# A change to a kernel

A Trainium2 kernel in raw Bass. Each change is traced through the code before it is run; then its result is given, and at the end why.

## The inputs

From the reference program:

~~~python
D_MODEL = 2048
BATCH = 1
SEQ = 256
DEPTH = 2
CHUNK = 64
Q_BLOCK = 128
MLA_HEADS = 8
MLA_Q_RANK = 512
MLA_KV_RANK = 512
MLA_NOPE = 128
MLA_ROPE = 64
MLA_V = 128
ROPE_THETA = 10000.0
GLA_HEADS = 4
GLA_DK = 128
GLA_DV = 256
GLA_GATE_RANK = 16
GLA_GATE_NORM = 16.0
SGU_BLOCK = 128
SGU_DFF = 2 * D_MODEL
SGU_HALF = SGU_DFF // 2
SGU_GROUPS = 16
SGU_GROUP_DIM = SGU_HALF // SGU_GROUPS
N_EXPERTS = 16
N_GROUPS = 4
EXPERTS_PER_GROUP = N_EXPERTS // N_GROUPS
GROUP_SCORE_K = 2
TOP_K = 2
D_EXPERT = 512
ALPHA = (2.0 * DEPTH) ** 0.25
BETA = (8.0 * DEPTH) ** -0.25
EPS = 1e-6
N_EVEN = (DEPTH + 1) // 2
N_ODD = DEPTH // 2
EVEN_WIDTHS = (MLA_Q_RANK, MLA_KV_RANK, MLA_ROPE,
               GLA_HEADS * GLA_DK, GLA_HEADS * GLA_DK, GLA_HEADS * GLA_DV,
               GLA_GATE_RANK, GLA_HEADS * GLA_DV)
EVEN_SPLITS = tuple(int(c) for c in np.cumsum(EVEN_WIDTHS)[:-1])
EVEN_IN = int(sum(EVEN_WIDTHS))
MIX_WIDTH = MLA_HEADS * MLA_V + GLA_HEADS * GLA_DV
~~~

The reference program's inputs, by name, type and shape:

~~~text
x: float32 [1, 256, 2048]
positions: int32 [1, 256]
ev_w_in: float32 [1, 2048, 4176]
ev_q_norm: float32 [1, 512]
ev_kv_norm: float32 [1, 512]
ev_w_uq: float32 [1, 512, 8, 192]
ev_w_ukv: float32 [1, 512, 8, 256]
ev_w_gk2: float32 [1, 16, 512]
ev_b_gk2: float32 [1, 512]
ev_gla_norm: float32 [1, 256]
ev_w_out: float32 [1, 2048, 2048]
od_w_in: float32 [1, 2048, 4096]
od_sgu_ln_g: float32 [1, 2048]
od_sgu_ln_b: float32 [1, 2048]
od_w_s: float32 [1, 16, 128, 128]
od_b_s: float32 [1, 16, 128]
od_w_out: float32 [1, 2048, 2048]
ln_mix_g: float32 [2, 2048]
ln_mix_b: float32 [2, 2048]
ln_ffn_g: float32 [2, 2048]
ln_ffn_b: float32 [2, 2048]
router_w: float32 [2048, 16]
router_b: float32 [16]
moe_w_gate: float32 [2, 16, 2048, 512]
moe_w_up: float32 [2, 16, 2048, 512]
moe_w_down: float32 [2, 16, 512, 2048]
~~~

## The kernel

This version passes the check below. Parts that the changes do not touch are left out, as marked.

~~~python
from contextlib import ExitStack
import numpy as np
import concourse.bass as bass
from concourse import mybir
ALU = mybir.AluOpType
ACT = mybir.ActivationFunctionType
AX_X = mybir.AxisListType.X
F32 = mybir.dt.float32
F32R = mybir.dt.float32r
I32 = mybir.dt.int32
P = 128
D = 2048
SEQ = 256
TT = SEQ // P
KT = D // P
NB = 512
NBLK = D // NB
DEPTH = 2
# ... lines 19 to 27 left out
NEXP, NGRP, EPG, DEXP = 16, 4, 4, 512
CAP = 64
NQUAD = NEXP // 4
ROUNDS = SEQ // CAP
# ... lines 32 to 48 left out
SB_MOE0 = SB_OUT0 + NBLK
SB_IN1 = SB_MOE0 + 3 * NEXP
SB_OUT1 = SB_IN1 + 8
SB_MOE1 = SB_OUT1 + NBLK
# ... lines 53 to 63 left out
    seen, group, before = [0, 0, 0], [], []
    for sb in range(SB_END):
# ... lines 66 to 77 left out
        seen[g] += 1
    return group, before
GROUP, LANDED = ring()
# ... lines 81 to 88 stand in the diff
    return [2 * n + i % 2 for n in (range(4) if i < 2 else range(2 * ((i - 2) // 2), 2 * ((i - 2) // 2) + 2))]
def mix_bank(k):
    return (6, 4, 5, 7, 4, 5, 4, 5)[k]
def freed_by(sb):
    return max(k for k in range(sb) if GROUP[k] == GROUP[sb]
               or GROUP[sb] == 2 and not (SB_MOE0 <= k < SB_IN1 or k >= SB_MOE1))
def dense(sb):
    return sb if sb < SB_MOE0 else sb - 3 * NEXP
# ... lines 97 to 102 stand in the diff
OVER_DVE = ["ranked", "placed", "weight", "product"] + [(w, p) for p in range(2) for w in ("y", "sum")]
CONST = {}
_at = 0
# ... lines 106 to 156 left out
def build(nc, A, out):
    with ExitStack() as ctx:
        def sem(name):
            return ctx.enter_context(nc.semaphore(name))
        at = [0]
        def sb(name, shape, dt=F32, offset=None):
            size = 4 * int(np.prod(shape[1:]))
            if offset is None:
                offset = at[0]
                at[0] += (size + 31) // 32 * 32
            return nc.alloc_sbuf_tensor_at(name, shape, dt, offset=base + offset)
# ... lines 168 to 172 left out
        w_all = sb("w_all", [P, 12, 4 * NB], offset=0)
        X = sb("X", [P, TT, D])
# ... lines 175 to 178 left out
        rows = sb("rows", [P, NBLK, 2, NB])
# ... lines 180 to 188 left out
        small = sb("small", [P, 160])
        flag = sb("flag", [P, DEPTH], I32)
# ... lines 191 to 196 left out
        def cst(name, n=P):
            a, b = CONST[name]
            return const[0:n, a:b]
        ident = cst("ident")
# ... lines 201 to 242 left out
        o3 = [b_at]
        def moe_buf(name, shape, dt=F32):
            t = sb(name, shape, dt, offset=o3[0])
            o3[0] += (4 * int(np.prod(shape[1:])) + 31) // 32 * 32
            return t
# ... lines 248 to 252 left out
        hT = (hT_even, hT_odd)
        xg_x = moe_buf("xg_x", [P, KT, MORE])
        y_hi = moe_buf("y_hi", [P, 2, NB], F32R)
        y_lo = moe_buf("y_lo", [P, 2, NB], F32R)
# ... lines 257 to 262 stand in the diff
        rank = moe_buf("rank", [P, TT, NEXP])
        comb = moe_buf("comb", [P, TT, NEXP])
        rank_o = moe_buf("rank_o", [P, TT, NEXP])
        comb_o = moe_buf("comb_o", [P, TT, NEXP])
        number_of = moe_buf("number_of", [P, NEXP], I32)
        hot = moe_buf("hot", [P, 4, NEXP])
        cur = moe_buf("cur", [P, TT, 4])
        weight = moe_buf("weight", [P, 4, TT])
        logitsT = moe_buf("logitsT", [P, SEQ])
        mix = moe_buf("mix", [MIX, NB], F32R)
        fold_r = moe_buf("fold_r", [P, NEXP], F32R)
        o4 = [b_at]
        UV = over("UV", [P, TT, 2 * D], o4)
        U, V = UV[:, :, 0:D], UV[:, :, D:2 * D]
        ws = over("ws", [P, GROUPS, P], o4)
# ... lines 278 to 281 left out
        stats = small[:, 0:TT * 4 * 6].rearrange("p (a n s) -> p a n s", a=TT, n=4)
        meanvar = small[:, 48:52].rearrange("p (a s) -> p a s", a=TT)
        inv_var = small[:, 52:54]
# ... lines 285 to 290 stand in the diff
        x_in = sem("x_in")
        out_stored = sem("out_stored")
        t_filled, t_high, t_low = sem("t_filled"), sem("t_high"), sem("t_low")
        gemm_out_a, gemm_out_v = sem("gemm_out_a"), sem("gemm_out_v")
        rows_used = sem("rows_used")
        ln_recip, ln_root, ln_shift, ln_scaled, x_ready = (sem(n) for n in ("ln_recip", "ln_root", "ln_shift",
                                                                              "ln_scaled", "x_ready"))
        r_filled, r_out, logits_out = sem("r_filled"), sem("r_out"), sem("logits_out")
        att_filled, att_out_a, att_out_v = sem("att_filled"), sem("att_out_a"), sem("att_out_v")
        bias_in = sem("bias_in")
        trig_ready, trig_done = sem("trig_ready"), sem("trig_done")
# ... lines 302 to 308 left out
        logits_done, sigm_done, sel_ready, rank_done, counted, rank_ready, flag_ready = (sem(n) for n in (
# ... lines 310 to 316 left out
        sgu_filled, sgu_out, wsT_copied, wsT_ready, v_ready, moe_over = (sem(n) for n in (
            "sgu_filled", "sgu_out", "wsT_copied", "wsT_ready", "v_ready", "moe_over"))
        chain_a, chain_v = sem("chain_a"), sem("chain_v")
        early_in = sem("early_in")
        landed = [[sem(f"landed{g}{j}") for j in range(4)] for g in range(3)]
        hi_done, lo_done_v, lo_done_p, used = sem("hi_done"), sem("lo_done_v"), sem("lo_done_p"), sem("used")
        lo_done_second = sem("lo_done_second")
        place_r_ready, twice_ready, ident_ready = (sem(n) for n in ("place_r_ready", "twice_ready", "ident_ready"))
        xg_fill, xg_out_a, xg_out_v = sem("xg_fill"), sem("xg_out_a"), sem("xg_out_v")
        gu_out, turned = sem("gu_out"), sem("turned")
# ... lines 327 to 332 stand in the diff
        def ge(eng, s, value):
            if not (isinstance(value, int) and value <= 0):
                eng.wait_ge(s, value)
        class Chain:
# ... lines 337 to 341 left out
            def wait(self):
                self.eng.wait_ge(self.s, self.n)
# ... lines 344 to 363 left out
        def moe_src(layer, e, part, j):
            return unit(A[("moe_w_gate_up", "moe_w_down")[part]][layer], e, j)
# ... lines 366 to 374 left out
        class Units:
# ... lines 376 to 380 left out
            def used(self, q, pos):
                return PER_QUAD * q + (4 * self.sb0 + self.index(q, pos) + 1)
# ... lines 383 to 387 left out
            def slot(self, q, pos):
                return self.ORDER[self.in_ring(q, pos) % 12]
            def landed(self, q, pos):
                if self.is_early(q, pos):
                    return early_in, 16 * (1 if self.sb0 == SB_MOE0 else 2)
                s, turns = self.slot(q, pos), self.in_ring(q, pos) // 12
                before = LANDED[self.sb0 + s // 4] - (1 if s >= 10 and self.sb0 == SB_MOE1 else 0)
                return landed[s // 4][s % 4], 16 * 4 * q + 16 * (before + turns + 1)
            def pair_freed(self, q, pos):
                return self.freed(q, pos + 1)
# ... lines 398 to 405 left out
            def weights(self, q, pos):
                if self.is_early(q, pos):
                    return early[:, self.index(q, pos) % 2, :].rearrange("p (c n) -> p c n", c=4)
                return w_all[:, self.slot(q, pos), :].rearrange("p (c n) -> p c n", c=4)
        block = ctx.enter_context(nc.Block())
        @block.sync
        def _(sp):
# ... lines 413 to 444 left out
            def stream(sb, w, b):
                for j in range(4):
                    moe = SB_MOE0 <= freed_by(sb) < SB_IN1
# ... lines 448 to 452 left out
            def experts(layer):
                U = Units(layer)
                number = {}
                def body(q, first, last):
# ... lines 457 to 461 left out
                    def fetch(pos, e, part, j):
                        at_e = 4 * q + e
# ... lines 464 to 468 left out
                        sp.wait_ge(used, U.pair_freed(q, pos))
                        s = U.slot(q, pos)
                        sp.dma_start(w_all[:, s:s + 2, :].rearrange("p u n -> p (u n)"),
                                     moe_src(layer, number[at_e] if layer and at_e >= 4 else at_e, part, j)) \
                            .then_inc(landed[s // 4][s % 4], 16)
# ... lines 474 to 476 left out
                    def down(pos, e):
                        for p in range(2):
# ... lines 479 to 488 stand in the diff
                many = sp.value_load(flag[0:1, layer:layer + 1])
                with sp.If(many > CAP):
                    sp.wait_ge(used, 4 * (SB_MOE0, SB_MOE1)[layer] + 12 * NEXP)
                    for r in range(1, ROUNDS):
                        with sp.Fori(0, NEXP) as e:
                            base = len(OVER_PE) * NEXP * (r - 1)
                            def two(before, src):
                                sp.wait_ge(over_pe[layer], len(OVER_PE) * e + (base + OVER_PE.index(before) + 1))
# ... lines 497 to 500 left out
                            for p in range(2):
                                two(("down", p - 1) if p else ("gu", 3), moe_src(layer, e, 1, p))
                    sp.wait_ge(over_pe[layer], len(OVER_PE) * NEXP * (ROUNDS - 1))
# ... lines 504 to 509 stand in the diff
            for b in range(NBLK):
                stream(SB_OUT1 + b, w_out1, b)
            moe(1)
            for k in range(TT * NBLK):
                n, a = k // TT, k % TT
                sp.wait_ge(x_ready, 3 * TT * NBLK + k + 1)
                sp.dma_start(out_v[:, a, n * NB:(n + 1) * NB], X[:, a, n * NB:(n + 1) * NB]).then_inc(out_stored, 16)
            sp.wait_ge(out_stored, 16 * TT * NBLK)
        @block.gpsimd
        def _(pool):
            def load_rows(g, b, n):
                if n:
                    pool.wait_ge(rows_used, n)
                for i, v in enumerate((g, b)):
                    pool.dma_start(rows[:, :, i, :], v.rearrange("o (n c) -> (o n) c", n=NBLK).partition_broadcast(P)) \
                        .then_inc(rows_in, 16)
            def load_mix(layer):
                pool.dma_start(mix_rows[:, :], A["mix_rows"][layer]).then_inc(mix_in, 16)
            def low_parts(sb, js=range(4)):
                for j in js:
                    pool.wait_ge(hi_done, 4 * dense(sb) + j + 1)
# ... lines 531 to 543 stand in the diff
                             (rbias[:], A["router_b"].rearrange("(o e) -> o e", o=1).partition_broadcast(P)),
                             (gains[:, 0, :], A["ev_q_norm"][0].rearrange("(t p) -> p t", t=4)),
                             (gains[:, 1, :], A["ev_kv_norm"][0].rearrange("(t p) -> p t", t=4)),
                             (gnorm[:], A["ev_gla_norm"].partition_broadcast(P)),
                             (posi[:], pos_v), (gb[:], A["mix_gb"][0])):
# ... lines 549 to 555 stand in the diff
            low_parts(SB_IN1, (0, 2, 3))
            load_rows(A["od_sgu_ln_g"], A["od_sgu_ln_b"], 1)
            pool.wait_ge(moe_over, 1)
            pool.dma_start(ws[:], A["od_w_s"][0].rearrange("g i j -> i g j")).then_inc(ws_in, 16)
# ... lines 560 to 566 stand in the diff
                pe.matmul(dst, hi_l, hi_r, start=start, stop=False)
                pe.matmul(dst, hi_l, lo_r, start=False, stop=False)
                return pe.matmul(dst, lo_l, hi_r, start=False, stop=stop)
# ... lines 570 to 895 left out
            halves = [slice(0, CAP), slice(CAP, 2 * CAP)]
            def experts(layer):
                U = Units(layer)
                pe.wait_ge(place_r_ready, NQUAD * layer + 1)
                gather(NQUAD * layer, 4, range(4))
                def body(q, first, last):
                    Q = NQUAD * layer + q
# ... lines 903 to 910 left out
                    def four_units(pos, j):
# ... lines 912 to 916 left out
                        ins.then_inc(used, 4)
                    def slots(e):
                        ge(pe, gu_out, 4 * Q + e + (0 if first and not e else 1))
                        if e == 0:
                            pe.wait_ge(twice_ready, Q + 1)
                        for a in range(TT):
# ... lines 923 to 928 stand in the diff
                        ge(pe, acc_done, 8 * (E - 1))
                        for c in range(4):
                            for h in range(2):
                                ins = pe.matmul(bank[6 + h][:, c * CAP:(c + 1) * CAP], gu_s[halves[h], c * P:(c + 1) * P],
                                                const[halves[h], halves[h]], start=True, stop=True)
                        if is_wide(layer, q, e):
                            for c in range(4):
# ... lines 936 to 959 stand in the diff
                        for j in range(4):
                            if e == 0:
                                for s in (xg_out_a, xg_out_v):
                                    pe.wait_ge(s, outs(Q) + (8 if wide else j + 1))
                            two_units(pos + 2 * j, bank[0],
                                      lambda c: xg[:, 4 * j + c, e * CAP:(e + 1) * CAP], j == 0, j == 3, again=wide)
# ... lines 966 to 982 stand in the diff
                        for p in range(2):
                            pe.wait_ge(y_lo_done, 2 * E + p)
                            pe.wait_ge(*U.landed(q, pos + 2 * p))
                            for h in range(2):
# ... lines 987 to 989 left out
                                ins.then_inc(used, 1)
                            if p == 0:
                                pe.wait_ge(slots_out, E + 1)
# ... lines 993 to 996 left out
                    def first_sums(e, following):
                        if following is not None:
                            pe.wait_ge(h_done, 4 * Q + following + 1)
                        if not is_wide(layer, q, e):
                            pe.wait_ge(slots_out, 4 * Q + e + 1)
                            scatter(e, 0)
# ... lines 1003 to 1008 left out
                    def rest_of_rows(j):
                        if j == 1:
                            pe.wait_ge(mix_gained, NBLK * layer + 1)
# ... lines 1012 to 1017 left out
                    for e in range(4):
                        if e == 0 and first:
                            up_gate(0, 0, rest_of_gather)
# ... lines 1021 to 1026 stand in the diff
                        if e < 3:
                            first_sums(e - 1, e)
                    if not last:
                        pe.wait_ge(place_r_ready, Q + 2)
                        pe.wait_ge(slots_out, 4 * Q + 4)
                        if is_wide(layer, q, 4):
                            pe.wait_ge(twice_ready, Q + 2)
# ... lines 1034 to 1047 stand in the diff
                for r in range(1, ROUNDS):
                    with pe.Fori(0, NEXP) as e:
                        def after(s, steps, name):
# ... lines 1051 to 1097 left out
            def moe(layer):
                route_tokens(layer)
                experts(layer)
                pe.wait_ge(flag_ready, layer + 1)
                many = pe.value_load(flag[0:1, layer:layer + 1])
                with pe.If(many > CAP):
                    pe.wait_ge(acc_done, 8 * NEXP * (layer + 1))
                    overflow(layer)
# ... lines 1106 to 1141 left out
        def _(act):
# ... lines 1143 to 1316 left out
            def experts(layer):
                U = Units(layer)
                def body(q, first, last):
                    Q = NQUAD * layer + q
# ... lines 1321 to 1326 left out
                    def silu(e):
                        E = 4 * Q + e
                        act.wait_ge(turned, E + 1)
                        ge(act, h_done, E)
                        ins = act.activation(gsil[:, :, 0:CAP], bank[6][:, 0:4 * CAP].rearrange("p (c s) -> p c s", c=4),
                                             ACT.Silu)
                        if is_wide(layer, q, e):
                            ins = act.activation(gsil[:, :, CAP:ALL], bank[6][:, 4 * CAP:8 * CAP]
                                                 .rearrange("p (c s) -> p c s", c=4)[:, :, 0:MORE], ACT.Silu)
                        ins.then_inc(silu_done, 1)
                    def slots(e):
                        E = 4 * Q + e
                        act.wait_ge(slots_filled, E + 1)
                        ge(act, scat_fill, 8 * E - 8)
                        act.copy(placeT[:, e % 2, :], bank[1][:, 0:SEQ]).then_inc(slots_out, 1)
                    def y_out(pos, e, p):
                        act.wait_ge(used, U.used(q, pos + 2 * p + 1))
                        ge(act, scat_fill, 8 * (4 * Q + e) + (0 if is_wide(layer, q, e - 1) else 4 * p - 4))
                        act.copy(y_hi[:, p, :], bank[2 + p][:]).then_inc(y_hi_done, 1)
                    def down_wide(pos, e, following):
                        for p in range(2):
                            act.wait_ge(used, U.used(q, pos + 2 * p + 1))
                            act.wait_ge(scat_fill, 8 * (4 * Q + e) + 4 * p)
                            for h in range(2):
                                ins = act.copy(y_hi[0:ALL, h, :], bank[2 + h][0:ALL, :])
                            ins.then_inc(y_hi_done, 1)
                        silu(following)
# ... lines 1354 to 1363 stand in the diff
                            slots(0)
# ... lines 1365 to 1375 stand in the diff
                for r in range(1, ROUNDS):
                    with act.Fori(0, NEXP) as e:
                        def after(s, steps, name):
# ... lines 1379 to 1385 left out
                        act.copy(placeT[:, 0, :], bank[1][:, 0:SEQ]).then_inc(A_, 1)
# ... lines 1387 to 1394 left out
            def moe(layer):
# ... lines 1396 to 1424 left out
                many = act.value_load(flag[0:1, layer:layer + 1])
# ... lines 1426 to 1464 left out
        def _(dve):
# ... lines 1466 to 1489 left out
            def block_stats(x, a, n):
                chain(dve.bn_stats(stats[:, a, n, :], x[:, a, n * NB:(n + 1) * NB]))
# ... lines 1492 to 1503 left out
            def gained(k, x, signal, ms, after=lambda m: None):
                for i, m in enumerate([*ms, None]):
                    if m is not None:
                        v = x[:, m % TT, m // TT * NB:(m // TT + 1) * NB]
                        dve.wait_ge(ln_scaled, TT * NBLK * k + m + 1)
                        chain(dve.tensor_tensor(v, v, rows[:, m // TT, 0, :], ALU.mult))
                    if i:
                        p = ms[i - 1]
                        v = x[:, p % TT, p // TT * NB:(p // TT + 1) * NB]
                        dve.wait_ge(chain_v, chain.n - (0 if m is None else 1))
                        dve.tensor_tensor(v, v, rows[:, p // TT, 1, :], ALU.add).then_inc(signal, 1)
                        after(p)
            def layer_norm(k, x, signal, after=lambda m: None):
                moments(k)
                dve.wait_ge(rows_in, 32 * {1: 1, 2: 2, 4: 3}[k])
                gained(k, x, signal, range(TT * NBLK), after)
                dve.wait_ge(signal, {1: 16, 2: 8, 4: 32}[k])
                dve.sem_inc(rows_used, 1)
            for j in range(4):
                dve.wait_ge(t_high, 2 * j + 2)
                v = (slice(None), slice(4 * j, 4 * j + 4))
                dve.tensor_tensor(xT_lo[v], x0T[v], xT_hi[v], ALU.subtract).then_inc(t_low, 2)
                split(0, n=TAIL, js=[j])
            def in0_out(b, half):
                dve.wait_ge(used, 4 * b + 4)
# ... lines 1529 to 1745 left out
            def route_tokens(layer):
# ... lines 1747 to 1761 left out
                    step(dve.tensor_tensor(d, d, cst("before").rearrange("p (i j) -> p i j", i=EPG).unsqueeze(1)
                                           .to_broadcast([P, n, EPG, EPG]), ALU.is_ge))
# ... lines 1764 to 1801 left out
                Q = NQUAD * layer
# ... lines 1803 to 1818 left out
            def one_hot(ranks, wide=False, ks=(0, 1)):
                for k in ks:
                    done = (place_r_ready, twice_ready)[k]
                    for a in range(TT):
                        if wide and k:
                            dve.tensor_scalar(place_r[:, a, 0, k, :], cst("iota0")[:, CAP:2 * CAP], ranks[:, a, 0:1], None,
                                              ALU.is_equal)
# ... lines 1826 to 1830 left out
            def counts(layer):
# ... lines 1832 to 1836 left out
                if layer:
                    cnt, work, left, onehot = (hot[:, i] for i in range(4))
                    best, number, swap = (route[:, 9, 0, i:i + 1] for i in range(3))
# ... lines 1840 to 1850 left out
                    step(dve.scalar_tensor_tensor(work, onehot, swap, cst("number"), ALU.mult, ALU.add))
# ... lines 1852 to 1884 left out
            def experts(layer):
                def body(q, first, last):
                    Q = NQUAD * layer + q
                    def weights():
                        ge(dve, acc_done, 8 * (4 * Q))
                        src = (comb, comb_o)[layer][:, :, bass.ds(4 * q, 4)] if layer == 0 or not first else comb[:, :, 0:4]
                        dve.tensor_copy(weight[:], src.rearrange("p a e -> p e a")).then_inc(weight_ready, 1)
                        dve.wait_ge(weight_ready, Q + 1)
                        if first:
                            dve.wait_ge(x_ready, 16 * layer + 8)
                    def places():
                        dve.wait_ge(slots_filled, 4 * Q + 4)
                        dve.tensor_copy(cur[:], (rank, rank_o)[layer][:, :, bass.ds(4 * q + 4, 4)]).then_inc(cur_ready, 1)
                        dve.wait_ge(cur_ready, (NQUAD - 1) * layer + q + 1)
                        one_hot(cur, is_wide(layer, q, 4))
                    def product(e):
                        E = 4 * Q + e
                        dve.wait_ge(silu_done, E + 1)
                        ge(dve, y_hi_done, 2 * (E - 1))
                        ins = dve.tensor_tensor(hT[e % 2][:, :, 0:CAP], gsil[:, :, 0:CAP],
                                                bank[7][:, 0:4 * CAP].rearrange("p (c s) -> p c s", c=4), ALU.mult)
                        if is_wide(layer, q, e):
                            ins = dve.tensor_tensor(hT_even[:, :, CAP:ALL], gsil[:, :, CAP:ALL], bank[6][:, 4 * CAP:8 * CAP]
                                                    .rearrange("p (c s) -> p c s", c=4)[:, :, MORE:2 * MORE], ALU.mult)
                        ins.then_inc(h_done, 1)
                    def y_out(e, p):
# ... lines 1911 to 1917 stand in the diff
                            for h in range(2):
# ... lines 1919 to 1931 stand in the diff
                            for h in range(2):
                                ins = dve.tensor_tensor(y_lo[0:ALL, h, :], bank[2 + h][0:ALL, :], y_hi[0:ALL, h, :], ALU.subtract)
                            ins.then_inc(y_lo_done, 1)
# ... lines 1935 to 1944 stand in the diff
                    for e in range(4):
                        if e == 0 and first:
# ... lines 1947 to 1950 left out
                            continue
                        if not (first and e == 1):
# ... lines 1953 to 1975 stand in the diff
                P_, A_, V_ = over_pe[layer], over_act[layer], over_dve[layer]
                for r in range(1, ROUNDS):
# ... lines 1978 to 1985 left out
                                ins = dve.tensor_scalar(place_r[:, a, 0, k, :], cst("iota0")[:, 0:CAP], cur[:, a, 0:1],
                                                        None, ALU.is_equal)
# ... lines 1988 to 2006 left out
            def moe(layer):
                route_tokens(layer)
                experts(layer)
                total = 8 * NEXP * (layer + 1)
                dve.wait_ge(flag_ready, layer + 1)
                many = dve.value_load(flag[0:1, layer:layer + 1])
                with dve.If(many > CAP):
                    dve.wait_ge(acc_done, total)
                    overflow(layer)
                    steps = len(OVER_DVE) * NEXP * (ROUNDS - 1)
                    dve.wait_ge(over_dve[layer], steps)
                    for n in range(NBLK):
                        for a in range(TT):
                            dve.bn_stats(stats[:, a, n, :], X[:, a, n * NB:(n + 1) * NB]).then_inc(over_dve[layer], 1)
                    dve.wait_ge(over_dve[layer], steps + TT * NBLK)
                dve.wait_ge(acc_done, total)
                dve.sem_inc(moe_over, 1)
                def after(m):
                    if layer == 0 and m >= 2:
                        transposed(T_IN1, m - 2)
                    if layer == 0 and m == 5:
                        s = 4 * GROUP[SB_IN1] + 1
                        dve.wait_ge(hi_done, 4 * dense(SB_IN1) + 2)
                        dve.tensor_tensor(w_lo[:, s, :], w_land[:, s, :], w_hi[:, 1, :], ALU.subtract) \
                            .then_inc(lo_done_second, 1)
                layer_norm((1, 4)[layer], X, x_ready, after)
# ... lines 2033 to 2074 left out
def blocks(w, rows=None):
# ... lines 2076 to 2079 left out
def laid_out(inputs):
# ... lines 2081 to 2099 left out
    rows = np.stack([x[n].reshape(DEPTH, NBLK, NB) for n in ("ln_mix_g", "ln_mix_b")], 1).reshape(DEPTH, 2 * NBLK, NB)
# ... lines 2101 to 2103 left out
def kernel(**inputs):
# ... lines 2105 to 2107 left out
    arrays, A = {}, {}
    for name, a in {**laid_out(inputs), "const": constants()}.items():
        a = np.ascontiguousarray(a)
        arrays[f"in_{name}"] = a
        A[name] = nc.dram_tensor(f"in_{name}", a.shape, mybir.dt.from_np(a.dtype), kind="ExternalInput").ap()
# ... lines 2113 to 2116 left out
~~~

## The check

Each version is built for the chip and then run in the instruction-level simulator with its race detector on. The run must end, and the outputs must be finite and agree with the reference within bounds. A version can fail by a data race, a semaphore race, a deadlock, NaN or inf, wrong values, a read of memory that it has not written, or a refusal by the build. The simulator fills memory that was never written with NaN and refuses most reads of bytes that still belong to an earlier tile.

## Change 1, to the kernel above

~~~diff
--- before.py
+++ after.py
@@ -81,8 +81,6 @@
 def landed_before(sb, j):
     moe = sum(SB_MOE0 <= k < SB_IN1 and GROUP[k] == GROUP[sb] for k in range(sb))
     return LANDED[sb] - (moe if j % 2 else 0)
-def sum_bank(a, h, final=None):
-    return 4 + 2 * a + h if final is None else ((0, 1, 4, 5), (6, 7, 0, 1))[final][2 * a + h]
 def state_of(i, k):
     return 2 * (i // 4) + i % 2, 2 * (i % 4 // 2) + k
 def heads_in(i):
@@ -97,6 +95,9 @@
 POOL_BLOCK = SB_IN1
 def low_count(sb, j):
     return 4 * (dense(sb) - (1 if sb > POOL_BLOCK else 0)) + j + 1
+PIECES = [(0, 0, NB), (1, 0, NB), (2, 0, NB), (3, 0, NB // 2), (3, NB // 2, NB // 2)]
+def added(k, a):
+    return 4 * k + 2 * a + 2 if k < 3 else 2 * k + 6 + a + 1
 OVER_PE = ([("xg", q) for q in range(8)] + ["slots"] + [("gu", j) for j in range(4)] + ["turned"]
            + [(w, p) for p in range(2) for w in ("down", "sum")])
 OVER_ACT = [("xg", q) for q in range(8)] + ["slots", "gu_out", "silu"] + [("y", p) for p in range(2)]
@@ -257,6 +258,7 @@
         rt = moe_buf("rt", [P, 2, 4, SEQ])
         early = sb("early", [P, 2, 4 * NB], offset=o3[0] - 4 * 2 * 4 * NB)
         place_r = moe_buf("place_r", [P, TT, 4, 2, CAP], F32R)
+        place_f = sb("place_f", [P, TT, 4, 2, CAP], offset=o3[0] - 4 * TT * 4 * 2 * CAP)
         placeT = moe_buf("placeT", [P, 2, SEQ], F32R)
         ident_r = moe_buf("ident_r", [P, P], F32R)
         route = moe_buf("route", [P, 16, TT, NEXP])
@@ -285,6 +287,8 @@
         rstd = small[:, 54:56]
         shift = small[:, 56:58]
         spare = [small[:, 58 + i:59 + i] for i in range(8)]
+        wslot = [spare[4 * i + 3] for i in range(DEPTH)]
+        root_table = [small[:, 66 + i:67 + i] for i in range(DEPTH)]
         bank = [ctx.enter_context(nc.psum_tensor(f"bank{i}", [P, NB], F32)) for i in range(8)]
         ident_in, const_in, rows_in, ws_in = sem("ident_in"), sem("const_in"), sem("rows_in"), sem("ws_in")
         xT_in = [sem(f"xT_in{q}") for q in range(4)]
@@ -327,6 +331,8 @@
         silu_done, h_done = sem("silu_done"), sem("h_done")
         cur_ready, weight_ready, slots_filled, slots_out = (sem(n) for n in (
             "cur_ready", "weight_ready", "slots_filled", "slots_out"))
+        last_in = [sem(f"last_in{n}") for n in range(NBLK)]
+        column_out, column_hi, column_lo = sem("column_out"), sem("column_hi"), sem("column_lo")
         y_hi_done, y_lo_done, scat_fill, acc_done = (sem(n) for n in ("y_hi_done", "y_lo_done", "scat_fill", "acc_done"))
         over_landed, over_pe, over_act, over_dve = ([sem(f"over{layer}_{n}") for layer in range(DEPTH)]
                                                     for n in ("landed", "pe", "act", "dve"))
@@ -479,10 +485,17 @@
                             fetch(pos + 2 * p, e, 1, p)
                     for e in range(4):
                         up_gate(12 * e, e)
-                        if e or not first:
+                        if (e or not first) and not (last and e == 3):
                             down(12 * e + 8, e - 1)
-                    if last:
-                        down(48, 3)
+                    for n in range(NBLK if last else 0):
+                        pos = 44 + 2 * n
+                        sp.wait_ge(used, U.pair_freed(q, pos))
+                        g, j = divmod(U.slot(q, pos), 4)
+                        for k, done in enumerate((landed[g][j], last_in[n])):
+                            at_e = 4 * q + 2 + k
+                            src = moe_src(layer, number[at_e] if layer else at_e, 1, n // 2)
+                            sp.dma_start(w_all[:, 4 * g + j + k, :], src[:, 4 * NB * (n % 2):4 * NB * (n % 2 + 1)]) \
+                                .then_inc(done, 16)
                 over_quads(sp, layer, body)
             def overflow(layer):
                 sp.wait_ge(flag_ready, layer + 1)
@@ -504,6 +517,11 @@
             def moe(layer):
                 experts(layer)
                 overflow(layer)
+                sp.wait_ge(used, 4 * (SB_MOE0, SB_MOE1)[layer] + 12 * NEXP - 8)
+                ge(sp, rows_used, (0, 2)[layer])
+                for i, v in enumerate((A["ln_ffn_g"], A["ln_ffn_b"])):
+                    sp.dma_start(rows[:, :, i, :], v[layer:layer + 1].rearrange("o (n c) -> (o n) c", n=NBLK)
+                                 .partition_broadcast(P)).then_inc(rows_in, 16)
             moe(0)
             for b in range(8):
                 stream(SB_IN1 + b, w_in1, (b + NBLK) % 8)
@@ -531,13 +549,12 @@
                     k = 4 * GROUP[sb] + j
                     pool.tensor_tensor(w_lo[:, k, :], w_land[:, k, :], w_hi[:, j, :], ALU.subtract) \
                         .then_inc(lo_done_p, 1)
-            def moe(layer):
-                pool.wait_ge(flag_ready, layer + 1)
-                many = pool.value_load(flag[0:1, layer:layer + 1])
+            def first_moe():
+                pool.wait_ge(flag_ready, 1)
+                many = pool.value_load(flag[0:1, 0:1])
                 with pool.If(many > CAP):
-                    pool.wait_ge(over_dve[layer], len(OVER_DVE) * NEXP * (ROUNDS - 1))
-                pool.wait_ge(h_done, NEXP * (layer + 1))
-                load_rows(A["ln_ffn_g"][layer:layer + 1], A["ln_ffn_b"][layer:layer + 1], (0, 2)[layer])
+                    pool.wait_ge(over_dve[0], len(OVER_DVE) * NEXP * (ROUNDS - 1))
+                pool.wait_ge(h_done, NEXP)
             pool.wait_ge(t_low, 8)
             pool.wait_ge(used, 16)
             for dst, src in ((rw[:], A["router_w"]),
@@ -549,7 +566,7 @@
                 pool.dma_start(dst, src, allow_slow_non_contiguous=True).then_inc(const_in, 16)
             load_mix(0)
             pool.wait_ge(ident_in, 16)
-            moe(0)
+            first_moe()
             pool.wait_ge(logits_done, 1)
             for dst, src in ((rw[:], A["router_w"]), (gb[:], A["mix_gb"][1])):
                 pool.dma_start(dst, src).then_inc(const_in, 16)
@@ -560,7 +577,6 @@
             pool.dma_start(bs[:], A["od_b_s"][0]).then_inc(ws_in, 16)
             pool.wait_ge(rows_used, 2)
             load_mix(1)
-            moe(1)
         @block.tensor
         def _(pe):
             def three(dst, hi_l, lo_l, hi_r, lo_r, start, stop):
@@ -923,6 +939,19 @@
                             ins = pe.matmul(bank[1][:, a * P:(a + 1) * P], place_r[:, a, e % 4, :, :]
                                             .rearrange("p k s -> p (k s)"), ident_r[:], start=True, stop=True)
                         ins.then_inc(slots_filled, 1)
+                    def slots_pair():
+                        pe.wait_ge(gu_out, 4 * Q + 3)
+                        pe.wait_ge(twice_ready, Q + 1)
+                        pe.wait_ge(weight_ready, Q + 1)
+                        for a in range(TT):
+                            for x in range(2):
+                                pe.matmul(bank[1][halves[x], a * P:(a + 1) * P], place_f[:, a, 2 + x, 0, :], ident,
+                                          start=True, stop=True)
+                        for x in range(2):
+                            for a in range(TT):
+                                ins = pe.matmul(bank[1][halves[x], SEQ:SEQ + 1], place_f[:, a, 2 + x, 0, :],
+                                                weight[:, 2 + x, a:a + 1], start=a == 0, stop=a == TT - 1)
+                        ins.then_inc(slots_filled, 2)
                     def turn(e):
                         E = 4 * Q + e
                         pe.wait_ge(gu_out, E + 1)
@@ -936,24 +965,52 @@
                                 ins = pe.matmul(bank[6][:, (4 + c) * CAP:(5 + c) * CAP], gu_x[:, c * P:(c + 1) * P],
                                                 cst("quarters"), start=True, stop=True)
                         ins.then_inc(turned, 1)
-                    def scatter(e, p, final=None):
+                    def scatter(e, p):
                         E = 4 * Q + e
                         pe.wait_ge(y_lo_done, 2 * E + p + 1)
-                        if final is None:
-                            ge(pe, acc_done, 8 * E + 4 * p)
+                        ge(pe, acc_done, 8 * E + 4 * p)
                         wide = is_wide(layer, q, e)
                         for a in range(TT):
-                            if final == 0 and a == 1:
-                                pe.wait_ge(acc_done, 8 * E - 2)
-                            if final == 1:
-                                pe.wait_ge(acc_done, 8 * E + 2 * a)
                             for k in range(2):
                                 for h in range(2):
                                     rows_h, at_h = (slice(0, ALL), h) if wide else (halves[h], p)
-                                    ins = pe.matmul(bank[sum_bank(a, h, final)][:], placeT[rows_h, e % 2, a * P:(a + 1) * P],
+                                    ins = pe.matmul(bank[4 + 2 * a + h][:], placeT[rows_h, e % 2, a * P:(a + 1) * P],
                                                     (y_hi, y_lo)[k][rows_h, at_h, :], start=k == 0, stop=k == 1)
                                     if k:
                                         ins.then_inc(scat_fill, 1)
+                    def pair_down(k, between=lambda: None):
+                        n, at_c, width = PIECES[k]
+                        pos = 44 + 2 * n
+                        if k < 4:
+                            pe.wait_ge(y_lo_done, 8 * Q + 3 + k)
+                        else:
+                            pe.wait_ge(y_lo_done, 8 * Q + 7)
+                        if at_c == 0:
+                            pe.wait_ge(*U.landed(q, pos))
+                            pe.wait_ge(last_in[n], 16 * (layer + 1))
+                        for c in range(4):
+                            if c == 2:
+                                between()
+                            for x in range(2):
+                                ins = pe.matmul(bank[2 + k % 2][halves[x], 0:width], hT[x][:, c, 0:CAP],
+                                                U.weights(q, pos + x)[:, c, at_c:at_c + width], start=c == 0, stop=c == 3)
+                        if k == 3:
+                            ins.then_inc(column_out, 1)
+                        else:
+                            ins.then_inc(used, 2)
+                    def pair_scatter(k):
+                        width = PIECES[k][2]
+                        if k == 3:
+                            pe.wait_ge(column_lo, layer + 1)
+                        else:
+                            pe.wait_ge(y_lo_done, 8 * Q + 5 + min(k, 3))
+                        if k >= 2:
+                            pe.wait_ge(acc_done, 8 * (4 * Q + 2) + added(k - 2, 1))
+                        for a in range(TT):
+                            for i in range(2):
+                                ins = pe.matmul(bank[4 + 2 * (k % 2) + a][:, 0:width], placeT[:, 0, a * P:(a + 1) * P],
+                                                (y_hi, y_lo)[i][:, k % 2, 0:width], start=i == 0, stop=i == 1)
+                            ins.then_inc(scat_fill, 2 if k < 3 else 1)
                     def up_gate(pos, e, after):
                         ge(pe, gu_out, 4 * Q + e)
                         wide = is_wide(layer, q, e)
@@ -966,17 +1023,18 @@
                             if wide and j % 2:
                                 four_units(pos + 2 * j - 2, j)
                             after(j)
-                    def down(pos, e, following, between=None):
+                    def down(pos, e, following):
                         E = 4 * Q + e
                         pe.wait_ge(h_done, E + 1)
                         for p in range(2):
                             ge(pe, y_lo_done, 2 * E + (0 if is_wide(layer, q, e - 1) else p - 1))
                             two_units(pos + 2 * p, bank[2 + p], lambda c: hT[e % 2][:, c, 0:CAP], True, True)
-                            if p == 0 and following is not None:
+                            if p == 0:
                                 turn(following)
-                                slots(following)
-                            if p == 0 and between:
-                                between()
+                                if last and following == 2:
+                                    slots_pair()
+                                else:
+                                    slots(following)
                     def down_wide(pos, e, following):
                         E = 4 * Q + e
                         pe.wait_ge(h_done, E + 1)
@@ -1021,6 +1079,9 @@
                             slots(0)
                             continue
                         up_gate(12 * e, e, rest_of_rows if first and e == 1 else second_sums(e - 2))
+                        if last and e == 3:
+                            turn(3)
+                            break
                         (down_wide if is_wide(layer, q, e - 1) else down)(12 * e + 8, e - 1, e)
                         if first and e == 1:
                             pe.wait_ge(x_ready, 16 * layer + 8)
@@ -1034,14 +1095,19 @@
                             gather_wide(Q + 1, 2 * (4 * Q + 2) + 1)
                         else:
                             gather(Q + 1, 4, down_rows=2 * (4 * Q + 2) + 1)
-                    first_sums(2, 3)
-                    if last:
-                        def sums_between():
-                            scatter(2, 1)
-                            pe.wait_ge(slots_out, 4 * Q + 4)
-                            scatter(3, 0, final=0)
-                        down(48, 3, None, sums_between)
-                        scatter(3, 1, final=1)
+                    if not last:
+                        first_sums(2, 3)
+                    else:
+                        pe.wait_ge(slots_out, 4 * Q + 4)
+                        pe.wait_ge(h_done, 4 * Q + 4)
+                        pair_down(0)
+                        pair_down(1, lambda: pair_scatter(0))
+                        pair_down(2, lambda: pair_scatter(1))
+                        pair_down(3)
+                        pair_scatter(2)
+                        pair_down(4)
+                        pair_scatter(3)
+                        pair_scatter(4)
                 over_quads(pe, layer, body)
             def overflow(layer):
                 P_, A_, V_ = over_pe[layer], over_act[layer], over_dve[layer]
@@ -1354,10 +1420,27 @@
                         slots(following)
                     def down(pos, e, following):
                         y_out(pos, e, 0)
-                        if following is not None:
-                            silu(following)
+                        silu(following)
+                        if last and following == 2:
+                            slots_pair()
+                        else:
                             slots(following)
                         y_out(pos, e, 1)
+                    def slots_pair():
+                        E = 4 * Q + 2
+                        act.wait_ge(slots_filled, E + 2)
+                        act.wait_ge(scat_fill, 8 * E - 8)
+                        act.copy(placeT[:, 0, :], bank[1][:, 0:SEQ]).then_inc(slots_out, 2)
+                        chain(act.copy(wslot[layer], bank[1][:, SEQ:SEQ + 1]))
+                    def pair_y(k):
+                        n, _, width = PIECES[k]
+                        if k == 3:
+                            act.wait_ge(column_out, layer + 1)
+                        else:
+                            act.wait_ge(used, U.used(q, 44 + 2 * n + 1))
+                        act.wait_ge(scat_fill, 8 * (4 * Q + 1) + 4 * k + 4 if k < 2 else 8 * (4 * Q + 2) + added(k - 2, 1))
+                        act.mul(y_hi[:, k % 2, 0:width], bank[2 + k % 2][:, 0:width], wslot[layer]) \
+                            .then_inc(column_hi if k == 3 else y_hi_done, 1)
                     for e in range(4):
                         if e == 0 and first:
                             up_gate(0, 0)
@@ -1365,11 +1448,17 @@
                             silu(0)
                             continue
                         up_gate(12 * e, e)
+                        if last and e == 3:
+                            break
                         (down_wide if is_wide(layer, q, e - 1) else down)(12 * e + 8, e - 1, e)
                     if not last:
                         tokens_out(Q + 1, is_wide(layer, q, 4))
                     else:
-                        down(48, 3, None)
+                        silu(3)
+                        act.activation(root_table[layer], ident[:, 0:1], ACT.Sqrt)
+                        chain.wait()
+                        for k in range(len(PIECES)):
+                            pair_y(k)
                 over_quads(act, layer, body)
             def overflow(layer):
                 P_, A_ = over_pe[layer], over_act[layer]
@@ -1911,7 +2000,7 @@
                         dve.wait_ge(y_hi_done, 2 * (4 * Q + e) + p + 1)
                         dve.tensor_tensor(y_lo[:, p, :], bank[2 + p][:], y_hi[:, p, :], ALU.subtract) \
                             .then_inc(y_lo_done, 1)
-                    def add(e, p, final=None):
+                    def add(e, p):
                         E = 4 * Q + e
                         ge(dve, acc_done, 8 * (E - 1) + 4 * p + 4)
                         for a in range(TT):
@@ -1919,13 +2008,27 @@
                                 dve.wait_ge(scat_fill, 8 * E + 4 * p + 2 * a + h + 1)
                                 n = 2 * p + h
                                 v = X[:, a, n * NB:(n + 1) * NB]
-                                dve.scalar_tensor_tensor(v, bank[sum_bank(a, h, final)][:], weight[:, e % 4, a:a + 1], v, ALU.mult,
+                                dve.scalar_tensor_tensor(v, bank[4 + 2 * a + h][:], weight[:, e % 4, a:a + 1], v, ALU.mult,
                                                          ALU.add).then_inc(acc_done, 1)
-                    def statistics(e, p, blocks=(0, 1)):
-                        dve.wait_ge(acc_done, 8 * (4 * Q + e) + 4 * p + 4)
-                        for n in (2 * p + h for h in blocks):
-                            for a in range(TT):
-                                block_stats(X, a, n)
+                    def pair_y(k):
+                        width = PIECES[k][2]
+                        if k == 3:
+                            dve.wait_ge(column_hi, layer + 1)
+                        else:
+                            dve.wait_ge(y_hi_done, 8 * Q + 5 + min(k, 3))
+                        dve.scalar_tensor_tensor(y_lo[:, k % 2, 0:width], bank[2 + k % 2][:, 0:width], wslot[layer],
+                                                 y_hi[:, k % 2, 0:width], ALU.mult, ALU.subtract) \
+                            .then_inc(column_lo if k == 3 else y_lo_done, 1)
+                    def pair_add(k):
+                        n, at_c, width = PIECES[k]
+                        for a in range(TT):
+                            dve.wait_ge(scat_fill, 8 * (4 * Q + 2) + added(k, a))
+                            v = X[:, a, n * NB + at_c:n * NB + at_c + width]
+                            dve.tensor_tensor(v, bank[4 + 2 * (k % 2) + a][:, 0:width], v, ALU.add) \
+                                .then_inc(acc_done, 2 if k < 3 else 1)
+                    def statistics(n, a):
+                        dve.wait_ge(acc_done, 8 * (4 * Q + 2) + added(*((n, a) if n < 3 else (4, 1))))
+                        block_stats(X, a, n)
                     def down_wide(e, following):
                         for p in range(2):
                             dve.wait_ge(y_hi_done, 2 * (4 * Q + e) + p + 1)
@@ -1935,10 +2038,9 @@
                             if p == 0:
                                 add(e, 0)
                         product(following)
-                    def down(e, following, more=False):
+                    def down(e, following, more):
                         y_out(e, 0)
-                        if following is not None:
-                            product(following)
+                        product(following)
                         if more:
                             places()
                         y_out(e, 1)
@@ -1953,23 +2055,37 @@
                             add(e - 2, 1)
                         if e == 1:
                             weights()
+                        if last and e == 3:
+                            product(3)
+                            break
                         if is_wide(layer, q, e - 1):
                             down_wide(e - 1, e)
                             continue
-                        down(e - 1, e, e == 3 and not last)
+                        down(e - 1, e, e == 3)
                         if e < 3:
                             add(e - 1, 0)
                     if not last:
                         tokens_out(Q + 1, is_wide(layer, q, 4))
-                    add(2, 0)
-                    if last:
-                        y_out(3, 0)
-                        add(2, 1)
-                        add(3, 0, final=0)
-                        statistics(3, 0, (0,))
-                        y_out(3, 1)
-                        statistics(3, 0, (1,))
-                        add(3, 1, final=1)
+                        add(2, 0)
+                    else:
+                        dve.wait_ge(acc_done, 8 * (4 * Q + 2))
+                        pair_y(0)
+                        pair_y(1)
+                        pair_add(0)
+                        statistics(0, 0)
+                        statistics(0, 1)
+                        pair_y(2)
+                        pair_add(1)
+                        statistics(1, 0)
+                        statistics(1, 1)
+                        pair_y(3)
+                        pair_add(2)
+                        statistics(2, 0)
+                        pair_y(4)
+                        pair_add(3)
+                        statistics(2, 1)
+                        pair_add(4)
+                        statistics(3, 0)
                         statistics(3, 1)
                 over_quads(dve, layer, body)
             def overflow(layer):
~~~

### Trace

1. Hunks, in order.
 - `sum_bank` goes. `PIECES` and `added` come.
 - `place_f` is an F32 view at `place_r`'s offset.
 - `wslot` = small columns 61 and 65; `root_table` = 66 and 67.
 - New semaphores: `last_in[0..3]`, `column_out/hi/lo`.
 - SP: the down weights of the last two experts are fetched column by column at pos 44..51. The rows load moves from Pool to SP. Pool keeps `first_moe` only.
 - PE: `slots_pair` (bank 1), `pair_down` (banks 2, 3), `pair_scatter` (banks 4 to 7); the last quad breaks after `turn(3)`.
 - ACT: `slots_pair`, `pair_y`, a Sqrt preload. DVE: `pair_y`, `pair_add`, `statistics(n, a)`.

2. `place_f`: `place_r` takes 4*2*4*2*64 = 4096 bytes, a multiple of 32, so `o3[0] - 4096` is exactly its start. The bytes are DVE's one-hots. PE waits `twice_ready >= Q+1`; the k=0 half is written earlier on the same engine and was already needed through `place_r_ready` for the gather. Both matmul operands (`place_f`, `ident`) are F32.

3. `slots_pair` on bank 1: x=0 fills partitions 0..63 and x=1 fills 64..127, with M=64 and N=128. Could `start` clear a live group? The weight column accumulates over a=0,1 with start at a=0. The x=0 group ends before x=1 starts, and the halves are different quadrants. The transposes in cols 0..255 accumulate nothing further. Weight column: `weight[:, 2+x, a:a+1]` is [P,1], guarded by `weight_ready >= Q+1`, raised at DVE's e=1 turn, earlier than `down(..., following=2)`.

4. `slots_filled`: two singles give 4Q+2, then +2 gives 4Q+4; ACT waits `E + 2` = 4Q+4. `slots_out` likewise reaches 4Q+4, which PE awaits. Is `placeT[:, 0]` still being read by expert 0? ACT waits `scat_fill >= 8E-8` = 8(4Q+1), which is all of expert 4Q's scatter, issued by PE in up_gate(2) or before. No live reader remains.

5. SP fetch: pos = 44, 46, 48, 50. Each pair increments one `landed[g][j]` by 16 and `last_in[n]` by 16. Before, each pair incremented `landed` once, so the `U.landed` formula and the odd-slot subtraction in `landed_before` still count right. PE waits both, `last_in[n]` at 16*(layer+1). Source half `n % 2` of unit pair `n // 2` is column block n, matching `n = 2*p + h` in `add`. `pair_freed` for pos 50 looks back 12 units, to 38 and 39 in up_gate 3, so nothing waits on itself. How `number` is filled is left out; the old code indexed it with the same experts.

6. `used`: after up_gate 3 it stands at +44. Pieces 0, 1, 2 add 2 each to reach +50, piece 3 raises `column_out`, piece 4 gives +52. `pair_y` waits `U.used(q, 45)` = +46, then +48, +50, `column_out`, then pos 51 = +52. The total is unchanged, so overflow and later streams see the old counts. The slots of n=3 are released only at piece 4, after both reads.

7. y counters start at 8Q+4 (experts through 4Q+1).
 - `pair_down`: k=0 waits 8Q+3 (bank 2 free), k=1 waits 8Q+4 (bank 3), k=2 waits 8Q+5 (pair_y 0), k=3 waits 8Q+6, k=4 waits 8Q+7. DVE's y_lo follows ACT's read, so both readers are finished.
 - `y_hi_done` waits: 8Q+5, 6, 7, column_hi, 8Q+8. `y_lo_done` mirrors this. Piece 3 increments neither, so four increments end at 8Q+8.

8. `added`: for k=0..2 (a=0,1) it gives 2,4; 6,8; 10,12; k=3 gives 13,14; k=4 gives 15,16. `pair_scatter` and `pair_add` both step 2,2 then 1,1, totalling 16, which equals two experts' 8.

9. y_hi/y_lo reuse: ACT k=0 waits 8(4Q+1)+4, expert 4Q+1's p=0 scatter; k=1 waits +8, its p=1; k>=2 waits scatter k-2. DVE writes y_lo only after the matching hi signal, so the same guard covers y_lo. Does ACT overwrite y_hi under DVE's pair_y(k-2)? Scatter k-2 itself waited for that subtraction.

10. Banks 4..7: k=0 has no `acc_done` wait. `turn(3)` waited `acc_done >= 8(E-1)` = 8(4Q+2), so the last add from these banks is finished. Banks 6, 7 also hold gate/up: PE's `h_done >= 4Q+4` covers product(3), which follows silu(3). Scatter k=2 (banks 4, 5) waits +4, k=3 (6, 7) waits +8, k=4 waits +12. No engine pair shares a bank unguarded.

11. Can the chain stick? DVE at e=3 runs add(1,1) and then product(3), so `turn(3)` gets its acc count. Then:
 - down0, ACT y0, DVE y0; half of down1, scatter0, rest of down1, ACT y1, DVE y1, add0.
 - down2 with scatter1 inside (8Q+6 reached), y2, add1; down3 was free at 8Q+6; y3 needs scatter1.
 - scatter2 needs 8Q+7 and acc +4; add2; down4 needs 8Q+7; y4 needs scat +12; scatter3 needs column_lo and +8; scatter4 needs 8Q+8 and +12.
 Every wait is met by something issued earlier.

12. `hT`: product(2) wrote hT[0], product(3) writes hT[1]; both survive until the pair. The accumulation groups for x=0,1 interleave in one bank but sit in separate quadrants, so `start` clears nothing of the other.

13. `wslot`: ACT copies it with `chain`, then `chain.wait()` before the first `mul`; DVE reads it only after that mul's signal. It spans all 128 partitions. Unused slots have weight 0, giving 0, not NaN. A [P,1] scale is legal per the Trainium skill's ScalarE LUT page. Other users of `spare`, and any of small columns 66, 67, are in omitted lines.

14. Arithmetic: y_hi = round(bank*w), y_lo = bank*w - y_hi. One scatter with K=128 sums both experts, and `pair_add` adds without weighting. This equals the old weighted sum. `statistics` runs for all eight (n, a), the last being the retained line `statistics(3, 1)`. Block 3 waits +16.

15. Rows: Pool's `h_done` and `over_dve` waits go. SP waits `used` at +184, and `rows_used >= 2` in layer 1. `rows` last served k=2, whose reader raised `rows_used`. `rows_in` reaches 32 (SP), 64 (Pool, after rows_used 1), 96 (SP, after rows_used 2), so no wait can be met by the wrong DMA. An alias of `rows` in an omitted line would matter; none is printed.

16. The Sqrt preload writes a column nobody reads, from the loaded `ident`. Seven more semaphores against the 256 on the core, of which some are reserved; the old total is omitted.

17. Weighing: no printed line fails. The riskiest new access is scatter 0 into bank 4 without its own `acc_done` wait, closed by `ge(pe, acc_done, 8 * (E - 1))` in `turn(3)`. What remains is hidden use of `small` columns or `rows`. The forecast is a pass.

Verdict before the run: it passes the check (chance of passing: 83 in 100).

### Result

The version read memory that it had not written, or went out of bounds.

~~~text
RuntimeError: Attempt to read data for sbuf tensor place_f_111 (id: 68) accessed memory that's potentially conflicting with
  - place_r_110 (line 168, 
~~~

## Trying a fix

The message says that a read of `place_f_111` met bytes that conflict with `place_r_110`, allocated at line 168; it is cut after that. Change 1 allocates `place_f` as a second tensor with `offset=o3[0] - 4 * TT * 4 * 2 * CAP`. That is 4*2*4*2*64 = 4096 bytes back, exactly the start of `place_r`. No printed instruction writes `place_f`: DVE's `one_hot` writes the bytes through `place_r`, and `slots_pair` reads them through `place_f`. The semaphores order the two, but the bytes belong to the other tensor. Trace step 2 checked the offset and the order, not the owner. The repair tried here is to supply an F32 access pattern of `place_r` itself. Changing the definition covers both matmuls, needs no space and leaves the weights unrounded. `wslot` and `root_table` are slices of `small`, so they are not the same slip.

~~~diff
--- before.py
+++ after.py
@@ -259,5 +259,5 @@
         early = sb("early", [P, 2, 4 * NB], offset=o3[0] - 4 * 2 * 4 * NB)
         place_r = moe_buf("place_r", [P, TT, 4, 2, CAP], F32R)
-        place_f = sb("place_f", [P, TT, 4, 2, CAP], offset=o3[0] - 4 * TT * 4 * 2 * CAP)
+        place_f = place_r[:].bitcast(F32)
         placeT = moe_buf("placeT", [P, 2, SEQ], F32R)
         ident_r = moe_buf("ident_r", [P, P], F32R)
~~~

Both matmul uses of `place_f` now name the tensor that `one_hot` wrote, at the same addresses and as F32 beside `ident` and `weight`. No byte, count or wait changes. The main risk is `bitcast`, which no printed line uses on an access pattern. The run stopped at the first `slots_pair`, so the paired down products, the column scatters and the hidden users of `small` are still untested. The counts in the trace hold, so a pass is likelier than not. Chance of passing: 73 in 100.

The patched version stopped with an error in the simulator.

~~~text
RuntimeError: Attempt to update semaphore #102 rows_in in software dma but it must start at 0 and instead its value is 32
~~~

### A second try, on top of the first

The first fault is gone: the run passed the `place_f` read and reached a second fault that it had hidden. The message says that a software DMA found `rows_in` at 32, where its first use has to start at 0. Change 1 moved the `ln_ffn` loads into `moe` on SP, whose two DMAs raise `rows_in` by 16 each, which is the 32. Pool still loads `od_sgu_ln_g` and `od_sgu_ln_b` through `load_rows`, its first increments of `rows_in`. Trace step 15 recounted 32, 64, 96 but not who raises them. The Trainium skill's DMA page also asks for a dedicated semaphore that is 0 at first DMA use. SP's loads therefore need their own: `layer_norm` waits on it for 32 at k=1 and 64 at k=4, and on `rows_in` for 32 at k=2. `landed` and `last_in` are raised by SP alone in the printed lines.

~~~diff
--- before.py
+++ after.py
@@ -295,4 +295,5 @@
         x_in = sem("x_in")
         out_stored = sem("out_stored")
+        ffn_rows_in = sem("ffn_rows_in")
         t_filled, t_high, t_low = sem("t_filled"), sem("t_high"), sem("t_low")
         gemm_out_a, gemm_out_v = sem("gemm_out_a"), sem("gemm_out_v")
@@ -522,5 +523,5 @@
                 for i, v in enumerate((A["ln_ffn_g"], A["ln_ffn_b"])):
                     sp.dma_start(rows[:, :, i, :], v[layer:layer + 1].rearrange("o (n c) -> (o n) c", n=NBLK)
-                                 .partition_broadcast(P)).then_inc(rows_in, 16)
+                                 .partition_broadcast(P)).then_inc(ffn_rows_in, 16)
             moe(0)
             for b in range(8):
@@ -1605,5 +1606,5 @@
             def layer_norm(k, x, signal, after=lambda m: None):
                 moments(k)
-                dve.wait_ge(rows_in, 32 * {1: 1, 2: 2, 4: 3}[k])
+                dve.wait_ge(*((rows_in, 32) if k == 2 else (ffn_rows_in, 32 * {1: 1, 4: 2}[k])))
                 gained(k, x, signal, range(TT * NBLK), after)
                 dve.wait_ge(signal, {1: 16, 2: 8, 4: 32}[k])
~~~

`rows_in` is 0 when Pool first raises it, and each wait asks for exactly the loads issued by then. `rows_used` still orders the three rewrites of `rows`. The patch adds one semaphore to an unknown total, and a wait on `rows_in` in an omitted line would now be short, though `layer_norm` is the only likely reader. The second layer's MoE has not been reached yet and may hide another fault. A pass is still clearly likelier. Chance of passing: 82 in 100.

The patched version passed the check.

The pass confirms both repairs together: `place_f` as a view of `place_r`, and `ffn_rows_in` for SP's loads. The patched version was not run on a chip. The two repairs remove what the check refuses and cost one more semaphore. They read the same bytes and wait for the same loads as before, so they quiet the check and change nothing in the data. Two corrections: step 15 did say who raises `rows_in` ("32 (SP), 64 (Pool"), and "three rewrites" are two, since layer 0's load waits for no `rows_used`. That `layer_norm` alone waits on `rows_in` was a guess at left-out lines.

## Why change 1 failed

The rule of the first fault comes from the check's own statement: the simulator refuses most reads of bytes that still belong to an earlier tile. Before the change, PE read the one-hots through `place_r`, the name that DVE's `one_hot` writes, so the owner of the bytes was never in question.

The second fault has another rule. The simulator wants a semaphore at 0 when a software DMA, one that Pool issues, first uses it. The Trainium skill's DMA page likewise asks for a semaphore dedicated to DMA that is 0 at first use. Before the change the printed loads of `rows` were all Pool's, so its first load found 0.

For the first fault a chip is likely unharmed (not run). `twice_ready` and the earlier `place_r_ready` order the read behind DVE's writes, an F32R element takes the same 4 bytes as F32, and the one-hots are only 0 or 1.

On a chip. Only the checker objects to this; by the code and the pages no harm to the result on a chip follows (not run).

The trace in hindsight. Step 2 checked order, address and dtype, but not under which name the bytes were written. It assumed that bytes written through `place_r` may be read through another tensor. The check's text and the diff, which shows `place_f` in its allocation and in the two matmuls of `slots_pair` with no writer, were enough for the forecast. The neighbouring overlay `early` is handed out under its own name by `U.weights`, and the printed lines do not show who writes it, so it gives no support for reading another tensor's data.

Step 15 wrote down the second fault without seeing it: it lists SP, Pool and SP as the raisers of `rows_in`. It asked whether a wait could be met by the wrong DMA, and not what value Pool's first DMA finds there. It also says that Pool's `h_done` and `over_dve` waits go. They go for layer 1 only: `first_moe` keeps both for layer 0, where they no longer guard a load of `rows`.

A recount of the semaphore values in steps 4 to 11 holds, and the patched version keeps them. Step 17 said that no printed line fails and named scatter 0 as the riskiest access, yet the aliased read was the new one that the check forbids.

To carry over. When a change lays a new tensor over the bytes of an existing one and reads them through it, look for a write through the new name before its first read; a semaphore on the old tensor's writer does not satisfy this simulator. When a change moves a DMA to another issuing engine, look for everything else that raises its semaphore: it must be 0 when Pool's first DMA uses it.
